# A change to a kernel

A Trainium2 kernel in raw Bass. Each change is traced through the code before it is run; then its result is given, and at the end why.

## The inputs

From the reference program:

~~~python
D_MODEL = 1024
BATCH = 1
SEQ = 1024
DEPTH = 1
N_META = 16
EPS = 1e-6
N_BRANCH = 4
POOL_WINDOWS = (2, 4, 8, 16)
POOL_GROUP = 64
POOL_W = POOL_GROUP * 4
MLA_HEADS = 8
QK_NOPE = 64
QK_ROPE = 32
V_DIM = 64
Q_RANK = 256
KV_RANK = 128
ROPE_THETA = 10000.0
MLA_W = MLA_HEADS * V_DIM
Q_BLOCK = 128
CONF_W = 256
CONF_K = 31
SC_W = 256
SC_K = 3
IN_SPLITS = (POOL_W, POOL_W,
             Q_RANK, KV_RANK, QK_ROPE, MLA_W,
             2 * CONF_W, CONF_W,
             3 * SC_W, SC_W,
             N_BRANCH * D_MODEL)
IN_W = sum(IN_SPLITS)
N_MEM = 256
D_MIX = D_MODEL
ML_HEADS = 4
ML_DH = D_MIX // 2 // ML_HEADS
ML_W = ML_HEADS * ML_DH
ML_CHUNK = 64
CONV_W = 4
FX_HEADS = 8
FX_DH = (D_MIX - ML_W) // FX_HEADS
FX_W = FX_HEADS * FX_DH
X_HEADS = 4
X_DH = D_MODEL // X_HEADS
D_FF = 4 * D_MODEL
IN_SIZES = (2 * ML_W, ML_W, ML_W, ML_HEADS, ML_HEADS, FX_W, FX_W, FX_W, FX_HEADS)
IN_COLS = 4 * ML_W + 2 * ML_HEADS + 3 * FX_W + FX_HEADS
def setup_inputs(seed=0):
    out = dict(first_inputs(seed))
    for name, value in second_inputs(seed + 1).items():
        if name != "x":
            out[name + "_2"] = value
    return out
def setup_inputs(seed=0):
    import zlib
    import numpy as np
    out = dict(_drawn_inputs(seed))
    spreads = {}
    factors = {'gate_bias': 8.0,
     'q_norm_g': 8.0,
     'kv_norm_g': 8.0,
     'conf_dw_b': 4.3,
     'conf_ln_g': 2.965,
     'conf_ln_b': 7.571,
     'ml_conv_b_2': 8.0,
     'ml_b_i_2': 64.0,
     'ml_b_f_2': 42.072,
     'fx_b_f_2': 34.928,
     'ln_x_2': 6.886,
     'ln_mem_2': 4.911}
    for name, (base, spread) in spreads.items():
        noise = np.random.default_rng([zlib.crc32(name.encode()), seed]).standard_normal(out[name].shape)
        drawn = base * np.exp(spread * noise) if base else spread * noise
        out[name] = __import__('jax').numpy.asarray(drawn.astype(out[name].dtype))
    for name, factor in factors.items():
        out[name] = (out[name] * factor).astype(out[name].dtype)
    return out
~~~

## The kernel

This version passes the check below. Parts that the changes do not touch are left out, as marked.

~~~python
from contextlib import ExitStack, contextmanager
import numpy as np
import concourse.bass as bass
from concourse import mybir
F32 = mybir.dt.float32
F32R = mybir.dt.float32r
ALU = mybir.AluOpType
ACT = mybir.ActivationFunctionType
AX = mybir.AxisListType
ds = bass.ds
P = 128
D = 1024
KT = D // P
S = 1024
ST = S // P
META = 16
L = META + S
HB = 512
NEG = -1.0e30
EPS = 1e-6
# ... lines 21 to 43 left out
FIRST = {}
_n = 0
for _name, _it, _w in SEGMENTS:
    FIRST[_name] = _n
# ... lines 48 to 57 left out
GROWS = ("pre", "post", "ln1", "lnx", "lnmem", "ln2", "lnf")
# ... lines 59 to 63 left out
class Steps:
    def __init__(self, order, banks, first):
        self.order, self.first = order, first
        self.keys = [first + (qb + 1) * P for qb in order]
        self.blocks = [qb + 1 + (1 if first else 0) for qb in order]
        self.chunks = [-(-nb // 4) for nb in self.blocks]
        self.cum = [0]
        for st in range(16):
            self.cum.append(self.cum[-1] + self.chunks[st % ST])
        self.per = self.cum[16]
        self.bank = banks
        self.width = [-(-n // HB) for n in self.keys]
# ... lines 76 to 87 left out
TILES = (4, 5, 6, 7, 0, 1, 2, 3)
HALVES = {"w_o": 0, "ml_v": 2, "fx_v": 3, "w_out": 4, "w_xo": 6, "ffn": 8}
class Chain:
    def __init__(self, eng, sem):
        self.eng, self.sem, self.n, self.base = eng, sem, 0, 0
# ... lines 93 to 97 left out
    def loop(self, i, iterations, per):
        n0 = self.n
        self.base, self.n = i * per + n0, 0
        yield
        assert self.n == per, (self.n, per)
        self.base, self.n = 0, n0 + iterations * per
def block_kernel(nc, x_d, meta_d, units_d, vecs_d, grows_d, consts_d, rope_d, poolw_d, mem_d, out_d):
# ... lines 105 to 112 left out
    with ctx:
# ... lines 114 to 117 left out
        A_hi = sb("A_hi", [P, KT, L], F32R)
        A_lo = sb("A_lo", [P, KT, L], F32R)
# ... lines 120 to 125 left out
        pool_w = sb("pool_w", [P, 2, P])
        stat = sb("stat", [P, 96])
# ... lines 128 to 143 left out
        def vec(name, j=0, rows=slice(0, P)):
            c = VEC[name] + j
            return vecs[rows, c:c + 1]
        X = xr("X", 0, [P, ST, D])
        M = xr("M", 0, [P, KT, S])
        mix = xr("mix", 0, [P, KT, S])
# ... lines 150 to 190 left out
        sc_hi = ar("sc_hi", 33024, [P, 2, S], F32R)
        sc_lo = ar("sc_lo", 41216, [P, 2, S], F32R)
# ... lines 193 to 195 left out
        pool_p = ar("pool_p", 16640, [P, 2, S])
        pool_sil = ar("pool_sil", 24832, [P, 2, S])
        pool_hi = ar("pool_hi", 0, [P, 2, S], F32R)
# ... lines 199 to 201 left out
        post_sq = ar("post_sq", 37120, [P, HB])
        ln1_t = norm_temps("ln1", 41216)
# ... lines 204 to 214 left out
        conv = ar("conv", 66752, [P, 2, S])
# ... lines 216 to 227 left out
        x_o = ar("x_o", 38912, [P, KT, S])
        mem_x = ar("mem_x", 74944, [P, 2, D])
        mem_hi = ar("mem_hi", 53376, [P, KT, 256], F32R)
        mem_lo = ar("mem_lo", 61568, [P, KT, 256], F32R)
        mem_t_ = (ar("lnmem_g", 69760, [P, D]), mem_x, ar("lnmem_sq", 61568, [P, D]))
        lnx_t = norm_temps("lnx", 16384)
        ln2_t = norm_temps("ln2", 0)
# ... lines 235 to 239 left out
        ps = ctx.enter_context(nc.psum_tensor("ps", [P, 8, HB], F32))
        def pair(k):
            return ps[:, 2 * k:2 * k + 2, :]
# ... lines 243 to 246 left out
        consts_in, meta_in, late_in, x_in = sem("consts_in"), sem("meta_in"), sem("late_in"), [sem(f"x_in{c}") for c in range(4)]
        in_evac = sem("in_evac")
        in_evac_v = sem("in_evac_v")
        s_norm = {k: sem(f"norm_{k}") for k in ("g", "std", "xn", "tr", "hi", "lo")}
        NORM = {"pre": (0, 0), "ln1": (9, 16), "lnmem": (17, 32), "lnx": (19, 48), "ln2": (27, 64)}
# ... lines 252 to 259 left out
        s_mla, s_fx = asems("mla", ("proj", "projV", "hi")), asems("fx", ())
        cz, cln_f, cln_m, cln_sq, cln_col, cln_std, cln_diag, cln_bc, cln_n, cln_s, cln_f2, cln_hi, cln_lo = (
            sem(f"conf_{k}") for k in ("z", "conv", "mean", "sq", "col", "std", "diag", "bc", "norm", "silu", "prod", "hi", "lo"))
        g_sig, g_mul = sem("gate_sig"), sem("gate_mul")
        GATED = {"mla": 0, "conf": KT, "sc": 2 * KT, "pool": 3 * KT}
        sc_f, sc_h, sc_l = sem("sc_f"), sem("sc_h"), sem("sc_l")
        pl_p, pl_mm, pl_f, pl_h, pl_l = (sem(f"pool_{k}") for k in ("p", "mm", "f", "h", "l"))
        sp_hi, sp_lo = sem("split_hi"), sem("split_lo")
        SPLIT = {"m": 0, "mix": KT, "xo": 2 * KT}
        x_moved = sem("x_moved")
        y_sq, y_cp, y_std, post_g_in, x_new = sem("y_sq"), sem("y_cp"), sem("y_std"), sem("post_g_in"), sem("x_new")
        y_new = sem("y_new")
        sw = {k: sem(f"sweep_{k}") for k in ("ml_v", "fx_v", "w_out", "w_xo", "ffn")}
# ... lines 273 to 278 left out
        xa = {k: sem(f"xa_{k}") for k in ("k", "v", "q", "sc", "nm", "p", "pn", "t", "pt", "vh", "o", "out")}
# ... lines 280 to 283 left out
        def _(sp):
# ... lines 285 to 305 left out
        def _(pool):
            def low(n, slot):
                pool.wait_ge(w_hi_ready, n + 1)
                nc.gpsimd.tensor_tensor(w_lo[:, slot, :], w_raw[:, slot, :], w_hi[:, slot, :].bitcast(F32),
                                        ALU.subtract).then_inc(w_lo_ready, 1)
            def lows(a, b):
                if a % 2:
                    low(a, 1)
                    a += 1
                with pool.Fori(0, (b - a) // 2) as i:
                    low(i * 2 + a, 0)
                    low(i * 2 + (a + 1), 1)
                if (b - a) % 2:
                    low(b - 1, 0)
            split = FIRST["ml_if"] + 2
            lows(0, split)
            for o, t in enumerate(TILES):
                pool.wait_ge(y_new, o + 1)
                nc.gpsimd.tensor_tensor(X[:, t, :], X[:, t, :], Y[:, t, :], ALU.add).then_inc(x_new, 1)
            lows(split, UNITS)
        @block.tensor
        def _(pe):
            def passes(outs, slot, off, kts, m, hi, lo, step=P, first=True, final=True):
                last = None
                for j, k in enumerate(kts):
                    o = off + j * step
                    for q, (w, v) in enumerate(((w_hi, hi), (w_hi, lo), (w_lo, hi))):
# ... lines 333 to 350 left out
            def norm(name, xn, tiles, pairs=(0, 1), free=None, between=None):
                s, (c0, _) = s_norm, NORM[name]
                for o in range(tiles):
                    if free is not None and o < 2:
                        free(o)
                    pe.wait_ge(s["xn"], c0 + o + 1)
                    if o >= 2:
                        pe.wait_ge(s["lo"], c0 + o - 1)
                    transposes(lambda j: xn[:, o % 2, j * P:(j + 1) * P],
                               lambda j: ps[:, 2 * pairs[o % 2] + j // 4, (j % 4) * P:(j % 4 + 1) * P], KT).then_inc(s["tr"], 1)
                    if between is not None:
                        between(o)
# ... lines 363 to 380 left out
            def sweep_unit(n, slot, kp, hi, lo, off, tiles=TILES, free=None, signal=True, bank=0):
                pe.wait_ge(w_lo_ready, n + 1)
                last = None
                for o, t in enumerate(tiles):
                    if kp == 0 and free is not None:
                        free(o)
                    tok = slice(off + t * P, off + (t + 1) * P)
                    for j in range(2):
                        k = 2 * kp + j
                        for q, (v, w) in enumerate(((hi, w_hi), (hi, w_lo), (lo, w_hi))):
                            last = nc.tensor.matmul(ps[:, bank + t, :], v[:, k, tok], w[:, slot, j * HB:(j + 1) * HB],
                                                    start=(k == 0 and q == 0), stop=(k == KT - 1 and q == 2))
                    if kp == 3 and signal and o + 1 < len(tiles):
                        last.then_inc(bank_done, 1)
                last.then_inc(unit_done, 1)
# ... lines 396 to 440 left out
            def attention(i, s, steps, q, k, v_of, p, pT, rows, head_ready, turn_ready):
                first, per, cum = steps.first, steps.per, steps.cum
                def scores(st):
                    hh, qb, n, _, _ = steps.of(st)
# ... lines 445 to 471 left out
                def values(st):
                    hh, qb, _, nb, _ = steps.of(st)
# ... lines 474 to 501 left out
            with pe.Fori(0, 4) as i:
# ... lines 503 to 535 left out
                passes([(ps[:, 5, :], slice(META, META + HB)), (ps[:, 6, :], slice(META + HB, L))],
                       (n0 + 1) % 2, 0, range(KT), P, A_hi, A_lo).then_inc(unit_done, 1)
                turn_output(i, s, 0, mla_o)
            pe.wait_ge(s_mla["res"], 5)
            n0 = FIRST["conf_in"]
            for u in range(6):
                if u in (2, 3):
                    pe.wait_ge(in_evac, 3 + u - 1)
                if u in (4, 5):
# ... lines 545 to 568 stand in the diff
                    pe.wait_ge(in_evac, 7 + {2: 1, 3: 2, 6: 2, 7: 2}[u])
                if u in (4, 5):
                    pe.wait_ge(in_evac_v, u - 3)
                if u in (6, 7):
                    pe.wait_ge(in_evac_v, u - 3)
                unit(n0 + u, (n0 + u) % 2, u % 2, 4 + u % 2 if u < 4 else None)
                if u == 1:
                    pe.wait_ge(cln_f, 1)
                    for t in range(2):
                        for hb in range(2):
# ... lines 579 to 588 left out
                if u == 5:
                    pe.wait_ge(cln_diag, 1)
                    for hb in range(2):
                        last = nc.tensor.matmul(ps[:, 6 + hb, :], ones, c_diag[:, 4 * hb:4 * hb + 4, :], start=True, stop=True)
# ... lines 593 to 595 left out
                pe.wait_ge(in_evac, 9 + (u + 1))
                unit(n0 + u, (n0 + u) % 2, u % 2, 4 + u % 2 if u < 2 else None)
            pe.wait_ge(in_evac, 9 + 6)
# ... lines 599 to 623 stand in the diff
            n0 = FIRST["ml_v"]
            def rows_read(o):
                if o == 4:
                    pe.wait_ge(r_f, 3)
            for kp in range(4):
                sweep_unit(n0 + kp, (n0 + kp) % 2, kp, A_hi, A_lo, META, free=rows_read)
            pe.wait_ge(sw["ml_v"], 4)
# ... lines 631 to 638 left out
            for u in range(2):
                pe.wait_ge(sw["ml_v"], 6 + 2 * u)
# ... lines 641 to 643 left out
            def ml_head(i):
# ... lines 645 to 653 left out
                for tb in range(2):
                    for sb_ in range(4 * tb + 4):
                        c0 = max(sb_ * P, tb * HB)
# ... lines 657 to 686 left out
            for kp in range(4):
                sweep_unit(n0 + kp, (n0 + kp) % 2, kp, A_hi, A_lo, META, tiles=range(ST),
                           free=lambda o: pe.wait_ge(ml["osig"], 4) if o == 4 else
# ... lines 690 to 710 left out
            c0 = NORM["lnx"][0]
# ... lines 712 to 778 left out
            def ffn_group(i, u0):
# ... lines 780 to 786 left out
                for kp in range(4):
                    pe.wait_ge(ff["lo"], i * 8 + (2 * kp + 3))
                    sweep_unit(n + (8 + kp), (n0 + kp) % 2, kp, U_hi, U_lo, 0,
                               free=lambda o: pe.wait_ge(ff["relu"], i * 8 + 8))
                for kp in range(4):
                    sweep_unit(n + (12 + kp), (n0 + kp) % 2, kp, U_hi, U_lo, 0,
                               free=lambda o: pe.wait_ge(sw["ffn"], i * 16 + (8 + o + 1)))
# ... lines 794 to 797 left out
        def _(act):
            chain = Chain(act, act_chain)
            fn = nc.scalar.activation
            def feed(n, slot, half):
                act.wait_ge(w_landed[slot], (half + 1) * 16)
                fn(w_hi[:, slot, :], w_raw[:, slot, :], ACT.Copy).then_inc(w_hi_ready, 1)
            def settle():
                act.sem_inc(settled, 1)
            def after(n_first, i, per, u):
                n = n_first + u
                if isinstance(i, int):
                    n += i * per
                    if n + 2 < UNITS:
                        act.wait_ge(unit_done, n + 1)
                        feed(n + 2, n % 2, (n + 2) // 2)
                else:
                    act.wait_ge(unit_done, i * per + (n + 1))
                    feed(i * per + (n + 2), n % 2, i * (per // 2) + (n + 2) // 2)
            def bank_ready(half, o, unit):
                if o + 1 < ST:
                    act.wait_ge(bank_done, 7 * half + o + 1)
                else:
# ... lines 820 to 847 stand in the diff
            act.dma_start(consts[:, :, :], consts_d).then_inc(consts_in, 16)
            for c in range(4):
                act.dma_start(X[:, 2 * c:2 * c + 2, :], x_t[:, 2 * c:2 * c + 2, :]).then_inc(x_in[c], 16)
            act.dma_start(pool_w[:, :, :], poolw_d).then_inc(late_in, 16)
            act.dma_start(rope[:, :], rope_d).then_inc(late_in, 16)
# ... lines 853 to 856 left out
            chain(fn(pre_t[2][0:META, :], meta_x[0:META, :], ACT.Square, accum_out=stat[0:META, 16:17]))
            fn(stat[0:META, 17:18], stat[0:META, 16:17], ACT.Sqrt, scale=1.0 / D, bias=vec("eps", rows=slice(0, META)))\
                .then_inc(s_norm["std"], 1)
            for t in range(ST + 1):
                if t < ST:
                    act.wait_ge(x_in[t // 2], 16)
                    chain(fn(pre_t[2][:, :], X[:, t, :], ACT.Square, accum_out=stat[:, t:t + 1]))
                    fn(stat[:, 8 + t:9 + t], stat[:, t:t + 1], ACT.Sqrt, scale=1.0 / D, bias=vec("eps")).then_inc(s_norm["std"], 1)
                act.wait_ge(s_norm["tr"], t + 1)
# ... lines 866 to 895 left out
            def attention(i, s, steps, p, pT, scale):
                first, per, cum = steps.first, steps.per, steps.cum
                def probs(st):
# ... lines 899 to 902 left out
                    fn(p[:, st % 2, 0:n], steps.scores(ps, st), ACT.Exp, bias=stat[:, 64 + st:65 + st], scale=scale,
                       accum_out=stat[:, 80 + st:81 + st]).then_inc(s["p"], 1)
# ... lines 905 to 926 left out
            with act.Fori(0, 4) as i, chain.loop(i, 4, 16 + 2):
# ... lines 928 to 941 left out
                fn(mla_k[0:64, 1, META:L], ps[0:64, 5:7, :], ACT.Copy).then_inc(s["projA"], 1)
# ... lines 943 to 947 left out
                act.wait_ge(s["res"], i + 2)
                settle()
                fn(mla_hi[:, ds(i, 1), :].rearrange("p a c -> p (a c)"), mla_tmp[:, :], ACT.Copy).then_inc(s["hi"], 1)
            n0 = FIRST["conf_in"]
            for u in range(6):
                done(n0, 0, 6, u)
                if u < 2:
                    chain(fn(c_gate[:, u, 0:META], ps[:, 4 + u, 0:META], ACT.Sigmoid))
                    fn(c_gate[:, u, META:L], pair(u), ACT.Sigmoid).then_inc(in_evac, 1)
                if u == 4:
                    act.wait_ge(cz, 2)
# ... lines 959 to 970 stand in the diff
                            act.wait_ge(unit_done, i * 6 + (n0 + u + 1))
                            act.wait_ge(g_mul, i * 4 + (GATED[b] + t + 1))
                            settle()
# ... lines 974 to 980 stand in the diff
                done(n0, 0, 8, u)
                if u < 2:
                    chain(fn(sc_c[:, u, 0:META], ps[:, 4 + u, 0:META], ACT.Copy))
                    fn(sc_c[:, u, META:L], pair(u), ACT.Copy).then_inc(in_evac, 1)
                if u >= 6:
                    fn(sc_sil[:, u - 6, :], pair(u % 2), ACT.Silu).then_inc(in_evac, 1)
                after(n0, 0, 8, u)
                if u == 2:
                    act.wait_ge(cln_n, 2)
                    fn(c_sq[:, :, :], c_acc[:, :, :], ACT.Square).then_inc(cln_sq, 1)
                if u == 4:
                    act.wait_ge(cln_col, 1)
                    fn(stat[:, 32:40], ps[:, 6, 0:8], ACT.Sqrt, scale=1.0 / 256, bias=vec("eps")).then_inc(cln_std, 1)
            for t in range(2):
                act.wait_ge(cln_n, 3 + t)
                fn(c_sq[:, t, :], c_acc[:, t, :], ACT.Silu, scale=vec("conf_ln_g", t), bias=vec("conf_ln_b", t)).then_inc(cln_s, 1)
            for t in range(2):
                act.wait_ge(cln_f2, t + 1)
                fn(conf_hi[:, t, :], c_acc[:, t, :], ACT.Copy).then_inc(cln_hi, 1)
            for t in range(2):
                act.wait_ge(sc_f, t + 1)
                act.wait_ge(cln_lo, 2)
                fn(sc_hi[:, t, :], sc_y[:, t, :], ACT.Copy).then_inc(sc_h, 1)
            act.wait_ge(sc_l, 2)
            n0 = FIRST["pool_in"]
            for t in range(2):
                in_u = n0 + t
                act.wait_ge(unit_done, in_u + 1)
                chain(fn(pv[:, t, 0:META], ps[:, 4 + t, 0:META], ACT.Copy))
                fn(pv[:, t, META:L], pair(t), ACT.Copy).then_inc(in_evac, 1)
                after(n0, 0, 4, t)
            for t in range(2):
                done(n0, 0, 4, 2 + t)
# ... lines 1014 to 1046 stand in the diff
            chain(fn(rows["u"][ML_F_ROW:ML_F_ROW + 4, :], ps[0:4, 0:2, :], ACT.Identity, bias=vec("b_i", rows=slice(0, 4))))
            act.sem_inc(r_f, 1)
            after(n0, 0, 1, 0)
            act.wait_ge(r_f, 3)
            hi64 = slice(64, 128)
            chain(fn(rows["e"][hi64, :], rows["f"][hi64, :], ACT.Abs))
            chain(fn(rows["e"][hi64, :], rows["e"][hi64, :], ACT.Exp, scale=-1.0))
            chain(fn(rows["e"][hi64, :], rows["e"][hi64, :], ACT.Ln, bias=1.0))
            act.sem_inc(r_ln, 1)
            act.wait_ge(s_norm["lo"], NORM_END["ln1"])
            act.dma_start(spill_d, X[:, :, :]).then_inc(x_moved, 16)
# ... lines 1058 to 1069 left out
            fn(em_col[:, :, :], ps[:, 6:8, :].rearrange("p a (b c) -> p (a b) c", c=P)[:, :, ML_F_ROW:ML_F_ROW + 4], ACT.Exp,
               scale=-1.0).then_inc(r_em, 1)
# ... lines 1072 to 1091 left out
            def ml_head(i, last):
# ... lines 1093 to 1095 left out
                for tb in range(2):
                    for sb_ in range(4 * tb + 4):
                        c0 = max(sb_ * P, tb * HB)
# ... lines 1099 to 1102 left out
                        bias = u_col[:, sb_, ds(i, 1)]
# ... lines 1104 to 1120 left out
                fn(stat[:, 8:16], stat[:, 0:8], ACT.Sqrt, scale=1.0 / P, bias=vec("eps")).then_inc(ml["std"], 1)
# ... lines 1122 to 1126 left out
                fn(mix[:, i, :], pair(2), ACT.Sigmoid).then_inc(ml["osig"], 1)
                after(n0, 0, 12, gate)
# ... lines 1129 to 1131 left out
            def fx_values():
                for kp in range(3):
                    after(n0, 0, 4, kp)
                for t in range(ST):
                    bank_ready(HALVES["fx_v"], t, n0 + 3)
                    fn(fx_v[:, t, :], ps[:, t, :], ACT.Identity).then_inc(sw["fx_v"], 1)
# ... lines 1138 to 1144 stand in the diff
                s = s_fx
                for hh in range(2):
                    act.dma_start(fx_q[96:97, hh, :], c_d[ds(i * 2 + hh, 1), :]).then_inc(s["aux"], 16)
                    act.dma_start(fx_k[64:65, hh, :], nc_d[ds(i * 2 + hh, 1), :]).then_inc(s["aux"], 16)
                for u in range(2):
                    act.wait_ge(unit_done, i * 2 + (n0 + u + 1))
                    fn(fx_q[0:64, u, :], ps[0:64, 2 * u:2 * u + 2, :], ACT.Identity).then_inc(s["projA"], 1)
                    fn(fx_k[0:64, u, :], ps[64:128, 2 * u:2 * u + 2, :], ACT.Identity).then_inc(s["projA"], 1)
# ... lines 1153 to 1159 stand in the diff
            for u in range(7):
                after(n0, 0, 8, u)
            act.dma_start(lnx_t[0][:, :], grows_d[GROWS.index("lnx"):GROWS.index("lnx") + 1, :].to_broadcast([P, D]))\
                .then_inc(s_norm["g"], 16)
            for o, t in enumerate(TILES):
                act.wait_ge(sw["w_out"], ST + o + 1)
                chain(fn(lnx_t[2][:, :], X[:, t, :], ACT.Square, accum_out=stat[:, 32 + t:33 + t]))
            fn(stat[:, 40:48], stat[:, 32:40], ACT.Sqrt, scale=1.0 / D, bias=vec("eps")).then_inc(s_norm["std"], 1)
            after(n0, 0, 8, 7)
            c0 = NORM["lnx"][0]
            def lnx_high(i, o, e):
                act.wait_ge(s_norm["tr"], i * 2 + (c0 + o + 1))
                settle()
                fn(A_hi[:, :, ds(i * (2 * P) + (META + o * P), P)],
                   pair((3, 0)[e]).rearrange("p a (b c) -> p (a b) c", c=P), ACT.Copy).then_inc(s_norm["hi"], 1)
            n0 = FIRST["x_k"]
            act.sem_inc(xa["k"], 2)
            act.sem_inc(xa["v"], 1)
# ... lines 1178 to 1197 left out
            with act.Fori(0, 4) as i:
                for u in range(2):
                    act.wait_ge(unit_done, i * 2 + (n0 + u + 1))
                    fn(x_q[:, u, :], pair(2 + u), ACT.Identity).then_inc(xa["q"], 1)
                    after(n0, i, 2, u)
                def xprob(qb):
                    act.wait_ge(xa["nm"], i * 8 + (qb + 1))
                    fn(x_p[:, qb % 4, :], ps[:, qb % 4, 0:256], ACT.Exp, bias=stat[:, 64 + qb:65 + qb], scale=0.0625,
                       accum_out=stat[:, 80 + qb:81 + qb]).then_inc(xa["p"], 1)
                def xcopy(qb):
                    act.wait_ge(xa["t"], i * 8 + (qb + 1))
                    fn(x_pT[:, :, qb * P:(qb + 1) * P], ps[:, 4 + qb % 2, 0:256].rearrange("p (a b) -> p a b", b=P),
                       ACT.Copy).then_inc(xa["pt"], 1)
# ... lines 1211 to 1214 left out
                    if qb + 3 < ST:
                        xprob(qb + 3)
                for dt in range(2):
# ... lines 1218 to 1229 stand in the diff
                for u in range(8):
                    act.wait_ge(unit_done, i * 16 + (n0 + u + 1))
                    if u >= 2:
                        act.wait_ge(ff["sq"], i * 8 + (u - 1))
                    fn(relu[:, u % 2, :], pair(ffn_pair(u)), ACT.Relu).then_inc(ff["relu"], 1)
                    after(n0, i, 16, u)
                    act.wait_ge(ff["sq"], i * 8 + (u + 1))
                    fn(U_hi[:, u, :], relu2[:, :], ACT.Copy).then_inc(ff["hi"], 1)
                for u in range(8, 16):
                    after(n0, i, 16, u)
# ... lines 1240 to 1242 left out
            act.dma_start(lnf_t[0][:, :], grows_d[6:7, :].to_broadcast([P, D])).then_inc(lf_g, 16)
            for o, t in enumerate(TILES):
                act.wait_ge(sw["ffn"], 8 + 56 + o + 1)
                chain(fn(lnf_t[2][:, :], X[:, t, :], ACT.Square, accum_out=stat[:, t:t + 1]))
                fn(stat[:, 8 + t:9 + t], stat[:, t:t + 1], ACT.Sqrt, scale=1.0 / D, bias=vec("eps")).then_inc(lf_std, 1)
        @block.vector
        def _(dve):
            chain = Chain(dve, dve_chain)
            v = nc.vector
            class Norm:
                def __init__(self, name, src, xn_t, dst_hi, dst_lo, order, col, off, pairs=(0, 1)):
                    self.name, self.src, self.t, self.hi, self.lo = name, src, xn_t, dst_hi, dst_lo
                    self.order, self.col, self.off, self.pairs = order, col, off, pairs
                    self.c0, self.g0 = NORM[name]
                    self.next = 0
                def xn(self):
                    o, c = self.next, self.col + 8 + self.next
                    self.next += 1
                    if o == 0:
                        dve.wait_ge(s_norm["g"], self.g0 + 16)
                    dve.wait_ge(s_norm["std"], STD[self.name] + o + 1)
                    chain(v.reciprocal(stat[:, c:c + 1], stat[:, c:c + 1]))
                    if o >= 2:
                        dve.wait_ge(s_norm["tr"], self.c0 + o - 1)
                    v.scalar_tensor_tensor(self.t[1][:, o % 2, :], self.src(self.order[o]), stat[:, c:c + 1], self.t[0][:, :],
                                           ALU.mult, ALU.mult).then_inc(s_norm["xn"], 1)
                def low(self, o):
                    dve.wait_ge(s_norm["hi"], self.c0 + o + 1)
                    cols = slice(self.off + self.order[o] * P, self.off + (self.order[o] + 1) * P)
                    v.tensor_tensor(self.lo[:, :, cols], pair(self.pairs[o % 2]).rearrange("p a (b c) -> p (a b) c", c=P),
                                    self.hi[:, :, cols].bitcast(F32), ALU.subtract).then_inc(s_norm["lo"], 1)
                def run(self):
                    if self.next == 0:
                        self.xn()
                    for o in range(len(self.order)):
                        if self.next < len(self.order) and self.next <= o + 1:
                            self.xn()
                        self.low(o)
            dve.wait_ge(s_norm["g"], 16)
            g, xn, _ = pre_t
# ... lines 1283 to 1364 left out
            dve.sem_inc(s_mla["res"], 1)
# ... lines 1366 to 1377 left out
                v.tensor_tensor(mla_tmp[:, :], pair(0).rearrange("p a b -> p (a b)"), sil_mg[:, :], ALU.mult).then_inc(s["res"], 1)
# ... lines 1379 to 1384 left out
            for t in range(2):
                dve.wait_ge(unit_done, n0 + 3 + t)
                chain(v.tensor_tensor(zc[:, t, 30:30 + META], ps[:, 4 + t, 0:META], c_gate[:, t, 0:META], ALU.mult))
                v.tensor_tensor(zc[:, t, 30 + META:30 + L], pair(t).rearrange("p a b -> p (a b)"), c_gate[:, t, META:L],
                                ALU.mult).then_inc(cz, 1)
            def first_tap(t):
                return v.tensor_scalar(c_acc[:, t, :], zc[:, t, META:META + S], vec("conf_w", 31 * t), vec("conf_b", t),
                                       ALU.mult, ALU.add)
            dve.wait_ge(cz, 2)
            v_taps = 7
            chain(first_tap(0))
            chain(first_tap(1))
            for tap in range(1, v_taps):
# ... lines 1398 to 1411 stand in the diff
                            dve.wait_ge(g_sig, i * 4 + (GATED[b] + t + 3))
                            m_j = M[:, ds(i * 4 + t, 1), :].rearrange("p a c -> p (a c)")
                            prod = pair(2 + e).rearrange("p a b -> p (a b)")
                            if first:
                                v.tensor_tensor(m_j, prod, sigs[e][:, :], ALU.mult).then_inc(g_mul, 1)
                            else:
                                v.tensor_tensor(gtmp[:, :], prod, sigs[e][:, :], ALU.mult).then_inc(g_mul, 1)
                                dve.wait_ge(g_mul, i * 4 + (GATED[b] + t + 3))
                                chain(v.tensor_tensor(m_j, m_j, gtmp[:, :], ALU.add))
                        if kind == "conv":
                            for tap in range(6 * h, 6 * h + 6):
                                for c in range(2):
                                    chain(v.scalar_tensor_tensor(
# ... lines 1425 to 1430 stand in the diff
            for t in range(2):
                dve.wait_ge(cln_m, 1)
                v.scalar_tensor_tensor(c_acc[:, t, :], pair(3).rearrange("p a b -> p (a b)"), -1.0 / 256, c_acc[:, t, :],
                                       ALU.mult, ALU.add).then_inc(cln_n, 1)
            for t in range(2):
# ... lines 1436 to 1438 left out
                v.tensor_tensor(sc_u[:, t, META:L], pair(t).rearrange("p a b -> p (a b)"), sc_c[:, t, META:L],
# ... lines 1440 to 1479 left out
            dve.sem_inc(pl_p, 1)
# ... lines 1481 to 1483 left out
            wadd(win_b, win_a, 4, 7)
            wadd(win_a, win_b, 8, 15, q64)
            chain(v.tensor_copy(win_a[0:64, META:L], win_b[0:64, META:L]))
# ... lines 1487 to 1493 stand in the diff
                v.scalar_tensor_tensor(pool_p[:, t, :], pair(2 + t).rearrange("p a b -> p (a b)"), vec("pool_scale", t),
                                       pool_sil[:, t, :], ALU.mult, ALU.mult).then_inc(pl_f, 1)
# ... lines 1496 to 1532 stand in the diff
            chain(v.memset(rows["one"][:, :], 1.0))
            n0 = FIRST["ml_if"]
            hi64 = slice(64, 128)
            dve.wait_ge(unit_done, n0 + 1)
            dve.sem_inc(r_f, 1)
            chain(v.tensor_scalar(rows["f"][hi64, :], ps[hi64, 0:2, :], vec("b_f", rows=hi64), None, ALU.add))
            dve.sem_inc(r_f, 1)
# ... lines 1540 to 1545 left out
            dve.sem_inc(r_u, 1)
# ... lines 1547 to 1574 left out
            def ml_head(i, next_k):
# ... lines 1576 to 1581 left out
                for tb in range(2):
                    for sb_ in range(4 * tb + 4):
                        c0 = max(sb_ * P, tb * HB)
# ... lines 1585 to 1630 left out
            dve.sem_inc(s_fx["res"], 1)
# ... lines 1632 to 1657 left out
            c0 = NORM["lnx"][0]
# ... lines 1659 to 1688 left out
            ln2 = Norm("ln2", lambda t: X[:, t, :], ln2_t, A_hi, A_lo, TILES, 0, META)
# ... lines 1690 to 1695 left out
            dve.sem_inc(ff["lo"], 1)
# ... lines 1697 to 1700 left out
                    v.tensor_tensor(relu2[:, :], relu[:, u % 2, :], relu[:, u % 2, :], ALU.mult).then_inc(ff["sq"], 1)
                    dve.wait_ge(ff["hi"], i * 8 + (u + 1))
                    v.tensor_tensor(U_lo[:, u, :], relu2[:, :], U_hi[:, u, :].bitcast(F32), ALU.subtract).then_inc(ff["lo"], 1)
# ... lines 1704 to 1722 left out
def _units(i):
# ... lines 1724 to 1745 left out
        for hb in range(2):
            for kp in range(4):
                put(slabs(w, kp, hb * HB))
    off = {}
# ... lines 1750 to 1752 left out
        off[nm] = c
# ... lines 1754 to 1795 left out
    for kp in range(4):
# ... lines 1797 to 1803 left out
    for kp in range(4):
# ... lines 1805 to 1865 left out
def kernel(**inputs):
# ... lines 1867 to 1869 left out
    pool_w = np.zeros((P, 2, P), np.float32)
# ... lines 1871 to 1891 left out
~~~

## The check

Each version is built for the chip and then run in the instruction-level simulator with its race detector on. The run must end, and the outputs must be finite and agree with the reference within bounds. A version can fail by a data race, a semaphore race, a deadlock, NaN or inf, wrong values, a read of memory that it has not written, or a refusal by the build. The simulator fills memory that was never written with NaN and refuses most reads of bytes that still belong to an earlier tile.

## Change 1, to the kernel above

~~~diff
--- before.py
+++ after.py
@@ -545,24 +545,34 @@
                     pe.wait_ge(cz, u - 3)
                 unit(n0 + u, (n0 + u) % 2, u % 2, 4 + u % 2 if u < 4 else None)
             pe.wait_ge(in_evac, 3 + 4)
-            def gates(b, kts, hi, lo):
+            def gates(b, kts, hi, lo, after_first=None, before_product=None):
                 n0 = FIRST[f"gates_{b}"]
-                with pe.Fori(0, KT // 4) as i:
+                def four_tiles(i):
                     for h in range(2):
                         for e in range(2):
                             u = 3 * h + e
                             pe.wait_ge(g_sig, i * 4 + (GATED[b] + 2 * h + e + 1))
                             unit(i * 6 + (n0 + u), (n0 + u) % 2, e)
+                            if after_first is not None and i == 0 and u == 0:
+                                after_first()
                         u = 3 * h + 2
                         pe.wait_ge(w_lo_ready, i * 6 + (n0 + u + 1))
+                        if before_product is not None and i == 0 and h == 0:
+                            before_product()
                         for e in range(2):
                             pe.wait_ge(g_mul, i * 4 + (GATED[b] + 2 * h + e + 1))
                             last = passes(halves(2 + e, off=0), (n0 + u) % 2, e * kts * P, range(kts), P, hi, lo)
                         last.then_inc(unit_done, 1)
-                pe.wait_ge(g_sig, GATED[b] + KT + 2)
-                pe.wait_ge(g_mul, GATED[b] + KT + 2)
+                if after_first is None:
+                    with pe.Fori(0, KT // 4) as i:
+                        four_tiles(i)
+                else:
+                    four_tiles(0)
+                    four_tiles(1)
             pe.wait_ge(s_mla["out"], 5)
             gates("mla", 4, mla_hi, mla_lo)
+            pe.wait_ge(g_sig, GATED["mla"] + KT + 2)
+            pe.wait_ge(g_mul, GATED["mla"] + KT + 2)
             n0 = FIRST["sc_in"]
             for u in range(8):
                 if u in (2, 3, 6, 7):
@@ -599,25 +609,32 @@
             pe.wait_ge(cln_lo, 2)
             gates("conf", 2, conf_hi, conf_lo)
             pe.wait_ge(sc_l, 2)
-            gates("sc", 2, sc_hi, sc_lo)
-            pe.wait_ge(late_in, 32)
-            for t in range(2):
-                pe.wait_ge(pl_p, t + 1)
-                for hb in range(2):
-                    last = nc.tensor.matmul(ps[:, 4 + 2 * t + hb, :], pool_w[:, t, :], pool_p[:, t, hb * HB:(hb + 1) * HB],
-                                            start=True, stop=True)
-                last.then_inc(pl_mm, 1)
+            def pool_products():
+                pe.wait_ge(late_in, 32)
+                pe.wait_ge(g_mul, GATED["sc"] + 2)
+                for t in range(2):
+                    pe.wait_ge(pl_p, t + 1)
+                    for hb in range(2):
+                        last = nc.tensor.matmul(ps[:, 4 + 2 * t + hb, :], pool_w[:, t, :], pool_p[:, t, hb * HB:(hb + 1) * HB],
+                                                start=True, stop=True)
+                    last.then_inc(pl_mm, 1)
+            gates("sc", 2, sc_hi, sc_lo, pool_products, lambda: pe.wait_ge(pl_f, 2))
             pe.wait_ge(pl_l, 2)
             gates("pool", 2, pool_hi, pool_lo)
-            def sweep(name, split, hi, lo, off, evac):
+            def sweep(name, split, hi, lo, off, evac, tiles=TILES, free=None):
                 n0 = FIRST[name]
                 for kp in range(4):
                     pe.wait_ge(sp_lo, SPLIT[split] + 2 * kp + 2)
-                    sweep_unit(n0 + kp, (n0 + kp) % 2, kp, hi, lo, off)
+                    sweep_unit(n0 + kp, (n0 + kp) % 2, kp, hi, lo, off, tiles=tiles, free=free)
                 for kp in range(4):
                     sweep_unit(n0 + 4 + kp, (n0 + kp) % 2, kp, hi, lo, off,
-                               free=lambda o: pe.wait_ge(evac, o + 1))
-            sweep("w_o", "m", A_hi, A_lo, META, y_cp)
+                               free=lambda o: pe.wait_ge(evac, tiles.index(TILES[o]) + 1))
+            def gates_read(o):
+                if o == 0:
+                    pe.wait_ge(g_sig, GATED["pool"] + KT + 2)
+                if o == 4:
+                    pe.wait_ge(g_mul, GATED["pool"] + KT + 2)
+            sweep("w_o", "m", A_hi, A_lo, META, y_cp, range(ST), gates_read)
             n0 = FIRST["ml_if"]
             norm("ln1", ln1_t[1], ST, (2, 3), lambda o: pe.wait_ge(y_cp, ST + 2 * o + 2), lead_in(NORM["ln1"][0], n0, 1))
             lead_out("ln1", n0, 1)
@@ -820,28 +837,28 @@
                     act.wait_ge(unit_done, unit + 1)
             def done(n_first, i, per, u):
                 act.wait_ge(unit_done, i * per + (n_first + u + 1))
-            def norm(s, src, xn_t, dst_hi, order, col, off, pairs=(0, 1), ready=None, then=None, ahead=None):
-                g, xn, sq = xn_t
-                j = GROWS.index(s)
-                c0, _ = NORM[s]
-                act.dma_start(g[:, :], grows_d[j:j + 1, :].to_broadcast([P, D])).then_inc(s_norm["g"], 16)
-                def stats(o):
-                    if ready is not None:
-                        ready(o)
-                    chain(fn(sq[:, :], src(order[o]), ACT.Square, accum_out=stat[:, col + o:col + o + 1]))
-                    fn(stat[:, col + 8 + o:col + 9 + o], stat[:, col + o:col + o + 1], ACT.Sqrt, scale=1.0 / D,
-                       bias=vec("eps")).then_inc(s_norm["std"], 1)
-                ahead = ahead or (len(order) if then is not None else 1)
-                for o in range(ahead):
-                    stats(o)
-                if then is not None:
-                    then()
-                for o, t in enumerate(order):
-                    if o + 1 < len(order) and o + 1 >= ahead:
-                        stats(o + 1)
-                    act.wait_ge(s_norm["tr"], c0 + o + 1)
-                    fn(dst_hi[:, :, off + t * P:off + (t + 1) * P], pair(pairs[o % 2]).rearrange("p a (b c) -> p (a b) c", c=P),
-                       ACT.Copy).then_inc(s_norm["hi"], 1)
+            class Norm:
+                def __init__(self, name, src, xn_t, dst_hi, order, col, off, pairs=(0, 1), ready=None):
+                    self.name, self.src, self.t, self.hi, self.order = name, src, xn_t, dst_hi, order
+                    self.col, self.off, self.pairs, self.ready, self.next = col, off, pairs, ready, 0
+                    j = GROWS.index(name)
+                    act.dma_start(xn_t[0][:, :], grows_d[j:j + 1, :].to_broadcast([P, D])).then_inc(s_norm["g"], 16)
+                def stats(self):
+                    o, c = self.next, self.col + self.next
+                    self.next += 1
+                    if self.ready is not None:
+                        self.ready(o)
+                    chain(fn(self.t[2][:, :], self.src(self.order[o]), ACT.Square, accum_out=stat[:, c:c + 1]))
+                    fn(stat[:, c + 8:c + 9], stat[:, c:c + 1], ACT.Sqrt, scale=1.0 / D, bias=vec("eps")).then_inc(s_norm["std"], 1)
+                def run(self):
+                    if self.next == 0:
+                        self.stats()
+                    for o, t in enumerate(self.order):
+                        if self.next < len(self.order) and self.next <= o + 1:
+                            self.stats()
+                        act.wait_ge(s_norm["tr"], NORM[self.name][0] + o + 1)
+                        fn(self.hi[:, :, self.off + t * P:self.off + (t + 1) * P],
+                           pair(self.pairs[o % 2]).rearrange("p a (b c) -> p (a b) c", c=P), ACT.Copy).then_inc(s_norm["hi"], 1)
             act.dma_start(meta_x[0:META, :], meta_d).then_inc(meta_in, 16)
             act.dma_start(vecs[:, :], vecs_d).then_inc(consts_in, 16)
             act.dma_start(pre_t[0][:, :], grows_d[0:1, :].to_broadcast([P, D])).then_inc(s_norm["g"], 16)
@@ -959,12 +976,12 @@
                 if u >= 4:
                     fn(sil_cg[:, u - 4, :], pair(u % 2), ACT.Silu).then_inc(in_evac, 1)
                 after(n0, 0, 6, u)
-            def gates(b, branch):
+            def gates(b, branch, after_first=None, before_last=None):
                 n0 = FIRST[f"gates_{b}"]
                 if b == "mla":
                     act.sem_inc(g_sig, 2)
                 sigs = (sig, sig_mla if b == "mla" else sig_b)
-                with act.Fori(0, KT // 4) as i:
+                def four_tiles(i):
                     for h in range(2):
                         for e in range(2):
                             u, t = 3 * h + e, 2 * h + e
@@ -974,7 +991,17 @@
                             fn(sigs[e][:, :], pair(e), ACT.Sigmoid, bias=vecs[:, ds(i * 4 + (VEC["gate_bias"] + 8 * branch + t), 1)])\
                                 .then_inc(g_sig, 1)
                             after(n0, i, 6, u)
+                            if after_first is not None and i == 0 and u == 0:
+                                after_first()
+                        if before_last is not None and i == 1 and h == 1:
+                            before_last()
                         after(n0, i, 6, 3 * h + 2)
+                if after_first is None and before_last is None:
+                    with act.Fori(0, KT // 4) as i:
+                        four_tiles(i)
+                else:
+                    four_tiles(0)
+                    four_tiles(1)
             gates("mla", 1)
             n0 = FIRST["sc_in"]
             for u in range(8):
@@ -1014,33 +1041,43 @@
                 fn(pool_sil[:, t, :], pair(t), ACT.Silu).then_inc(in_evac, 1)
                 after(n0, 0, 4, 2 + t)
             gates("conf", 2)
-            gates("sc", 3)
-            for t in range(2):
-                act.wait_ge(pl_f, t + 1)
-                fn(pool_hi[:, t, :], pool_p[:, t, :], ACT.Copy).then_inc(pl_h, 1)
-            gates("pool", 0)
-            def split_hi(key, src, ready):
-                for k in range(KT):
+            def pool_high():
+                for t in range(2):
+                    act.wait_ge(pl_f, t + 1)
+                    fn(pool_hi[:, t, :], pool_p[:, t, :], ACT.Copy).then_inc(pl_h, 1)
+            gates("sc", 3, after_first=pool_high)
+            def split_hi(src, ready, tiles=range(KT)):
+                for k in tiles:
                     ready(k)
                     fn(A_hi[:, k, META:L], src[:, k, :], ACT.Copy).then_inc(sp_hi, 1)
-            act.wait_ge(g_mul, 4 * KT + 3)
-            split_hi("m", M, lambda k: None)
+            def m_ready(k):
+                act.wait_ge(g_mul, GATED["pool"] + 8 if k < 5 else 4 * KT + 3)
+            gates("pool", 0, before_last=lambda: split_hi(M, m_ready, range(2)))
+            split_hi(M, m_ready, range(2, KT))
             act.wait_ge(sp_lo, SPLIT["m"] + KT)
             act.dma_start(X[:, :, :], x_t).then_inc(x_moved, 16)
             act.dma_start(post_g[:, :], grows_d[1:2, :].to_broadcast([P, D])).then_inc(post_g_in, 16)
             n0 = FIRST["w_o"]
-            for hb in range(2):
+            ln1 = None
+            for hb, tiles in enumerate((range(ST), TILES)):
                 for kp in range(3):
                     after(n0, 0, 8, 4 * hb + kp)
-                for o, t in enumerate(TILES):
+                if hb:
+                    act.wait_ge(y_sq, 1)
+                    ln1 = Norm("ln1", lambda t: X[:, t, :], ln1_t, A_hi, TILES, 32, META, (2, 3),
+                               ready=lambda o: act.wait_ge(x_new, o + 1))
+                for o, t in enumerate(tiles):
                     bank_ready(HALVES["w_o"] + hb, o, n0 + 4 * hb + 3)
-                    chain(fn(post_sq[:, :], ps[:, t, :], ACT.Square, accum_out=stat[:, 8 * hb + t:8 * hb + t + 1]))
+                    c = 8 * hb + t
+                    chain(fn(post_sq[:, :], ps[:, t, :], ACT.Square, accum_out=stat[:, c:c + 1]))
                     fn(Y[:, t, hb * HB:(hb + 1) * HB], ps[:, t, :], ACT.Identity).then_inc(y_cp, 1)
+                    if hb:
+                        fn(stat[:, 24 + t:25 + t], stat[:, c:c + 1], ACT.Sqrt, scale=1.0 / D, bias=stat[:, 16 + t:17 + t])\
+                            .then_inc(y_std, 1)
+                        if o >= 5:
+                            ln1.stats()
                 after(n0, 0, 8, 4 * hb + 3)
-            act.wait_ge(y_sq, 1)
-            fn(stat[:, 24:32], stat[:, 16:24], ACT.Sqrt, scale=1.0 / D, bias=vec("eps")).then_inc(y_std, 1)
-            norm("ln1", lambda t: X[:, t, :], ln1_t, A_hi, TILES, 32, META, (2, 3),
-                 ready=lambda o: act.wait_ge(x_new, o + 1))
+            ln1.run()
             n0 = FIRST["ml_if"]
             done(n0, 0, 1, 0)
             act.wait_ge(r_f, 1)
@@ -1138,7 +1175,11 @@
                 after(n0, 0, 4, 3)
             act.wait_ge(ml["out"], 5)
             act.wait_ge(mem_in, 16)
-            norm("lnmem", lambda t: mem_x[:, t, :], mem_t_, mem_hi, range(2), 0, 0, (2, 3), then=fx_values)
+            lnmem = Norm("lnmem", lambda t: mem_x[:, t, :], mem_t_, mem_hi, range(2), 0, 0, (2, 3))
+            lnmem.stats()
+            lnmem.stats()
+            fx_values()
+            lnmem.run()
             act.wait_ge(s_fx["out"], 1)
             n0 = FIRST["fx_heads"]
             with act.Fori(0, 4) as i, chain.loop(i, 4, 0):
@@ -1153,7 +1194,7 @@
                     after(n0, i, 2, u)
                 attention(i, s, FX_STEPS, fx_p, fx_pT, 0.125)
                 act.wait_ge(s["pv"], i * 16 + 16)
-            split_hi("mix", mix, lambda k: act.wait_ge(s_fx["res"], max(2, k - 2)))
+            split_hi(mix, lambda k: act.wait_ge(s_fx["res"], max(2, k - 2)))
             act.wait_ge(sp_lo, SPLIT["mix"] + KT)
             act.dma_start(X[:, :, :], spill_d).then_inc(x_moved, 16)
             n0 = FIRST["w_out"]
@@ -1218,12 +1259,16 @@
                     act.wait_ge(xa["o"], i * 2 + (dt + 1))
                     settle()
                     fn(x_o[:, ds(i * 2 + dt, 1), :].rearrange("p a c -> p (a c)"), pair((3, 0)[dt]), ACT.Identity).then_inc(xa["out"], 1)
-            split_hi("xo", x_o, lambda k: act.wait_ge(xa["out"], 2 + k + 1))
+            split_hi(x_o, lambda k: act.wait_ge(xa["out"], 2 + k + 1))
             n0 = FIRST["w_xo"]
             for u in range(7):
                 after(n0, 0, 8, u)
-            norm("ln2", lambda t: X[:, t, :], ln2_t, A_hi, TILES, 0, META, (0, 1),
-                 ready=lambda o: act.wait_ge(sw["w_xo"], ST + o + 1), then=lambda: after(n0, 0, 8, 7), ahead=6)
+            ln2 = Norm("ln2", lambda t: X[:, t, :], ln2_t, A_hi, TILES, 0, META, (0, 1),
+                       ready=lambda o: act.wait_ge(sw["w_xo"], ST + o + 1))
+            for o in range(6):
+                ln2.stats()
+            after(n0, 0, 8, 7)
+            ln2.run()
             act.wait_ge(s_norm["lo"], NORM_END["ln2"])
             n0 = FIRST["ffn"]
             def ffn_group(i):
@@ -1398,14 +1443,15 @@
                 for t in range(2):
                     chain(v.scalar_tensor_tensor(c_acc[:, t, :], zc[:, t, META + tap:META + tap + S], vec("conf_w", 31 * t + tap),
                                                  c_acc[:, t, :], ALU.mult, ALU.add))
-            def gates(b, first, kind):
+            def gates(b, first, kind, before_last=None):
                 n0 = FIRST[f"gates_{b}"]
                 if first:
                     dve.sem_inc(g_mul, 2)
                 sigs = (sig, sig_mla if b == "mla" else sig_b)
-                per = {"conv": 24, "add": 4}[kind]
-                with dve.Fori(0, KT // 4) as i, chain.loop(i, KT // 4, per):
+                def four_tiles(i):
                     for h in range(2):
+                        if before_last is not None and i == 1 and h == 1:
+                            before_last()
                         dve.wait_ge(unit_done, i * 6 + (n0 + 3 * h + 3))
                         for e in range(2):
                             t = 2 * h + e
@@ -1425,6 +1471,12 @@
                                         c_acc[:, c, :], zc[:, c, ds(i * 12 + (META + v_taps + tap), S)],
                                         vecs[:, ds(i * 12 + (VEC["conf_w"] + 31 * c + v_taps + tap), 1)],
                                         c_acc[:, c, :], ALU.mult, ALU.add))
+                if before_last is None:
+                    with dve.Fori(0, KT // 4) as i, chain.loop(i, KT // 4, {"conv": 24, "add": 4}[kind]):
+                        four_tiles(i)
+                else:
+                    four_tiles(0)
+                    four_tiles(1)
             gates("mla", True, "conv")
             dve.sem_inc(cln_f, 1)
             n0 = FIRST["sc_in"]
@@ -1487,7 +1539,6 @@
             chain(pool_mean(1))
             dve.sem_inc(pl_p, 1)
             gates("conf", False, "add")
-            gates("sc", False, "add")
             for t in range(2):
                 dve.wait_ge(pl_mm, t + 1)
                 dve.wait_ge(in_evac, 14 + t)
@@ -1496,37 +1547,41 @@
             for t in range(2):
                 dve.wait_ge(pl_h, t + 1)
                 v.tensor_tensor(pool_lo[:, t, :], pool_p[:, t, :], pool_hi[:, t, :].bitcast(F32), ALU.subtract).then_inc(pl_l, 1)
-            gates("pool", False, "add")
-            dve.sem_inc(g_mul, 1)
+            gates("sc", False, "add")
             def split_lo_tile(key, src, k):
                 dve.wait_ge(sp_hi, SPLIT[key] + k + 1)
                 v.tensor_tensor(A_lo[:, k, META:L], src[:, k, :], A_hi[:, k, META:L].bitcast(F32), ALU.subtract)\
                     .then_inc(sp_lo, 1)
-            def split_lo(key, src):
-                for k in range(KT):
+            gates("pool", False, "add", before_last=lambda: (split_lo_tile("m", M, 0), split_lo_tile("m", M, 1)))
+            dve.sem_inc(g_mul, 1)
+            def split_lo(key, src, tiles=range(KT)):
+                for k in tiles:
                     split_lo_tile(key, src, k)
-            split_lo("m", M)
-            dve.wait_ge(y_cp, 2 * ST)
-            chain(v.tensor_tensor(stat[:, 16:24], stat[:, 0:8], stat[:, 8:16], ALU.add))
+            split_lo("m", M, range(2, KT))
+            dve.wait_ge(y_cp, ST)
+            chain(v.tensor_scalar(stat[:, 16:24], stat[:, 0:8], 1.0 / D, EPS, ALU.mult, ALU.add))
             dve.sem_inc(y_sq, 1)
-            dve.wait_ge(y_std, 1)
-            chain(v.reciprocal(stat[:, 24:32], stat[:, 24:32]))
             dve.wait_ge(post_g_in, 16)
             dve.wait_ge(x_moved, 16)
             ln1 = Norm("ln1", lambda t: X[:, t, :], ln1_t, A_hi, A_lo, TILES, 32, META, (2, 3))
             def new_y(o):
                 t = TILES[o]
+                dve.wait_ge(y_cp, ST + o + 1)
+                dve.wait_ge(y_std, o + 1)
+                chain(v.reciprocal(stat[:, 24 + t:25 + t], stat[:, 24 + t:25 + t]))
                 v.scalar_tensor_tensor(Y[:, t, :], Y[:, t, :], stat[:, 24 + t:25 + t], post_g[:, :], ALU.mult, ALU.mult)\
                     .then_inc(y_new, 1)
-            for o in range(3):
+            for o in range(7):
                 new_y(o)
-            for o in range(ST):
-                ln1.xn()
-                if o + 3 < ST:
-                    new_y(o + 3)
-                if o >= 1:
-                    ln1.low(o - 1)
-            ln1.low(ST - 1)
+                if o in (5, 6):
+                    ln1.xn()
+            ln1.low(0)
+            new_y(7)
+            ln1.xn()
+            for o in range(1, ST):
+                ln1.low(o)
+                if o + 2 < ST:
+                    ln1.xn()
             dve.wait_ge(s_norm["lo"], NORM_END["ln1"])
             for nm in ("u", "m", "b", "f"):
                 chain(v.memset(rows[nm][:, :], 0.0))
~~~

### Trace

1. The hunks, in order.
- PE `gates`: the loop body becomes `four_tiles(i)`, run under `Fori` or unrolled. The closing `g_sig`/`g_mul` waits leave the function and are kept after "mla" only.
- PE sc/pool: the pool matmuls (banks 4-7) move inside the sc gates after unit 0, with `pl_f` waited before the first product. `sweep` gets `tiles` and `free`. The first half of w_o runs in order 0..7, guarded by `gates_read`.
- ACT `norm` becomes class `Norm` with `stats` and `run`.
- ACT `gates`: `after_first` and `before_last` hooks.
- ACT: `pool_high` runs inside the sc gates, and M tiles 0 and 1 are split inside the pool gates. In w_o there is a per-tile `y_std`, and `ln1.stats()` is called inside the second half. lnmem, ln2 and the `split_hi` calls are rewritten.
- DVE `gates`: a `before_last` hook. The pool product and `pool_lo` move before the sc gates. Two `split_lo` tiles come early, `y_sq` rises after half 0, and `new_y` works per tile.
- The Pool queue is not altered.

2. Gate counts. `g_mul` starts at 2 and gains 8 per branch: 10 after mla, 18 after conf, 26 after sc, 34 after pool, and 35 after the `sem_inc`. `g_sig` goes likewise to 34. With the closing waits gone after conf, may sc unit 0 overwrite banks 0-1 early? It waits for `g_sig` 17, which the sigmoid of conf tile 6 sets, the last reader of pair 0. Unit 1 waits for 18. The products wait for `g_mul` 17 and 18 in the same way. That closes.

3. Pool matmuls on banks 4-7. `pe.wait_ge(g_mul, GATED["sc"] + 2)` is 18, so all conf products have been read. DVE reads pairs 2 and 3 after `pl_mm`, and the sc product waits for `pl_f` 2 before writing them. Bank collisions between PE and DVE, which the Trainium skill's PSUM page calls errors, are therefore kept apart.

4. Could ACT, blocked in `pool_high`, starve PE? ACT runs `after(n0, i, 6, u)` for u=0 first, which feeds unit n0+2. PE then issues the pool matmuls, needing `late_in`, `g_mul` 18 and `pl_p`, all set earlier. DVE, past the conf gates, needs `pl_mm` and `in_evac` 14 and 15, which ACT raised before the conf gates. `pl_f` follows, then `pl_h` and `pl_l`. There is no cycle. `pool_hi` occupies bytes 0 to 8192, clear of `sc_hi` at 33024 and `sc_lo` at 41216. The offset of conf's operands is left out, but `pl_f` follows `pl_mm`, and the tensor engine page states that matmuls complete in program order, so the conf reads are over.

5. Early split of M in the pool gates. At i=1, h=1, ACT has waited for unit_done n0+6+4+1, the last unit that projects from A. The remaining product reads `pool_hi` and `pool_lo`, so writing `A_hi` tiles 0 and 1 is free. `m_ready` waits for 24+8=32, meaning that the product of pool tile 5 is done. The adds of tiles 0 to 4 precede that product through `chain`, whose body is left out, and k<5 uses no later tile. DVE has finished i=1, h=0 (2+24+6=32) before it waits for `sp_hi`, so no cycle arises. Tiles 5 to 7 wait for 35.

6. w_o first half. With `tiles=range(ST)`, bank t waits at o=0 for `g_sig` 34 and at o=4 for `g_mul` 34. These cover the readers of banks 0-3 and 4-7. In the second half tile TILES[o] waits for `y_cp` at `range(8).index(TILES[o]) + 1`, so o=0 (t=4) waits for 5, the fifth evacuation of half 0. That matches ACT's order `range(ST)`. The `bank_done` counts 1..7 and 8..14 agree on both sides.

7. Statistics. `stat[:, 16:24]` becomes the half-0 sum times 1/D plus EPS, and the Sqrt adds the half-1 sum times 1/D, with column 16+t as its bias. The value is the mean square plus EPS. ACT waits for `y_sq` before reading it, and DVE's wait for `y_cp` 8 precedes `y_sq`. `ln1_t` starts at 41216, above `post_sq`, which ends at 37120+2048=39168.

8. The new calls in the w_o loop: "if o >= 5: ln1.stats()". The first call has index 0 and runs `ready(0)`, which is `act.wait_ge(x_new, 1)`. Who raises `x_new`? Only the Pool queue: "nc.gpsimd.tensor_tensor(X[:, t, :], ...).then_inc(x_new, 1)". In program order that stands behind `lows(0, split)` with `split = FIRST["ml_if"] + 2`. Can Pool reach it while ACT is still in the loop?

9. By numbers, let W be the first unit of w_o. It has eight units, W to W+7. PE runs ml_if's unit straight after that sweep, and ACT calls `done` and `after` for ml_if straight after w_o's, so ml_if is W+8. The SEGMENTS table is left out, but these consecutive calls fix it. Then split is W+10, and `lows(0, split)` ends with `low` for unit W+9, which waits for `w_hi_ready` W+10.

10. Who gives that count? `feed` adds one per unit, and `after` on unit n feeds n+2. In half 1 ACT runs `after(n0, 0, 8, 4 * hb + kp)` for kp 0..2, that is units W+4, W+5 and W+6, feeding up to W+8. The count is then W+9. Unit W+9 is fed by `after(n0, 0, 8, 4 * hb + 3)`, and that line stands after the whole inner loop.

11. The inner loop, half 1. At o=0..4 ACT evacuates and raises `y_cp` and `y_std`. DVE meets `y_std` 1 and issues `new_y(0)`, so `y_new` reaches 1. At o=5 ACT does the same and then enters `ln1.stats()`, waiting for `x_new` 1. Pool has done `low` up to unit W+8 at most and waits for `w_hi_ready` W+10, where 9 more than W is all there is. ACT cannot reach the `after` that feeds W+9 until `x_new` rises.

12. Is there a way out? `low` has no other source of `w_hi_ready`, and Pool's program puts the adds strictly after the lows. The previous order ran `after` for W+7 before any wait on `x_new`, so the constant +2 suited it; this diff leaves Pool's split as it was. PE can finish unit W+7 unhindered, so `unit_done` is not what is missing. The circle is ACT waiting for `x_new`, Pool waiting for `w_hi_ready`, and `w_hi_ready` waiting for ACT.

13. The remaining places. DVE's own order (new_y 0..6, with xn after 5 and 6) would need `y_std` 6 and the ACT statistics, which are stopped by the same wait. ln2 takes six `stats` before `after` of unit 7, the same order as the old `ahead=6`. Its `ready` waits only for `sw["w_xo"]`, not for a Pool result. lnmem keeps two stats, `fx_values`, then the rest.

14. Weighing. The gate, pool and split moves close. The stall at o=5 of the second half of w_o depends on no timing: ACT's queue order and Pool's queue order require each other on every schedule. Nothing earlier was found to fail, so the forecast is that ACT and Pool hang in w_o, with PE and DVE stopping behind them.

Verdict before the run: it deadlocks (chance of passing: 4 in 100).

### Result

The version deadlocked.

~~~text
DeadlockException: Deadlock detected!
simulate(): machine quiescent with 36 timeline(s) still parked — deadlock:
  core 0 I-11007: parked on SemWait { wait: SyncWait { sync_type: semaphore, id: 189, ant_name: Some("x_new"), wait_mode: sem_ge_imm, wait_value: Some(1), wait_reg: None }, receive_overhead_ns: 8 }
  core 0 I-13716: parked on SemWait { wait: SyncWait { sync_type: semaphore, id: 118, ant_name: Some("norm_std"), wait_mode: sem_ge_imm, wait_value: Some(10), wait_reg: None }, receive_overhead_ns: 7 }
[cut]
~~~

## Trying a fix

Steps 8 to 12 found this circle. The wait for `x_new` 1 is ACT's first `ln1.stats()`; the wait for `norm_std` 10 is likely DVE's first `ln1.xn()`. The message is cut. Pool must reach its adds without unit W+9, so its split must end after unit W+8.

~~~diff
--- before.py
+++ after.py
@@ -318,5 +318,5 @@
                 if (b - a) % 2:
                     low(b - 1, 0)
-            split = FIRST["ml_if"] + 2
+            split = FIRST["ml_if"] + 1
             lows(0, split)
             for o, t in enumerate(TILES):
~~~

`lows(0, split)` now ends with unit W+8 and waits for `w_hi_ready` W+9, which ACT supplies before the inner loop. ACT's three early statistics need only `new_y` 0 to 2. PE's ml_if unit needs `w_lo_ready` W+9, raised before the adds, and `lows` handles either parity of its start. The risk is a race in left-out buffer offsets or in the other moves, which the stall hid. Chance of passing: 85 in 100.

The patched version passed the check.

The pass confirms that ending the first `lows` after unit W+8 breaks the circle; the patched version was not run on a chip. It cures the fault: ACT's feed of W+9 is no longer needed before `x_new`. All moves of the change stay. It gives up `low` for W+9 ahead of Pool's adds. The three `ln1.stats()` calls could instead follow the last `after`, at the cost of their early start. Naming DVE for `norm_std` rested on left-out `STD`.

## Why change 1 failed

A queue cannot pass its own blocked wait, so whatever stands behind the wait cannot help to satisfy it; this follows from each queue running its instructions in program order. The passing kernel had the same split, and was protected because its `after(n0, 0, 8, 4 * hb + 3)` preceded `norm("ln1", ...)`. A chip would hang likewise (not run); the Trainium skill's page on debugging hangs lists unsatisfiable semaphore waits as a cause.

The trace in hindsight. The forecast was right, by the real cause. Steps 8 to 11 decided it and hold when recounted, as do `g_mul` 18, 32 and 35, `g_sig` 34 and the `y_cp` wait of 5. Step 13 reads loosely: at o=5 ACT raises `y_std` 6 before the blocked wait, so of the two things named there only the ln1 statistics are stopped.

Step 9 inferred unit numbers with SEGMENTS left out, and the count in step 10 assumes the first two feeds, also left out. The parked wait and the pass after a one-line repair bear both out. Step 4 left conf's offsets open and step 5 relied on the unprinted body of `chain`; the patched version carries the same moves and passed the simulator, which settles nothing about the chip. No second fault showed.

To carry over. When a wait on another engine's result moves earlier in a queue, list what the moved-past instructions supply (here the feed of the next weight unit) and check whether the awaited engine, or any engine it waits for in turn, needs any of it before it signals, down to constants such as `+ 2`.
